# A change to a kernel

A Trainium2 kernel in raw Bass. Each change is traced through the code before it is run; then its result is given, and at the end why.

## The inputs

From the reference program:

~~~python
D_MODEL = 1024
BATCH = 1
SEQ = 1024
DEPTH = 1
DEC_BATCH = 8
DEC_SEQ = 4
PAST_LEN = 4096
PAGE_SIZE = 128
D_MIX = D_MODEL
HG_WIDTH = D_MIX // 2
HG_HEADS = 4
HG_DK = HG_WIDTH // HG_HEADS
HG_DV = HG_DK
HG_CHUNK = 64
NSA_WIDTH = D_MIX - HG_WIDTH
NSA_HEADS = 8
NSA_DK = NSA_WIDTH // NSA_HEADS
NSA_KV_HEADS = 2
NSA_GROUP = NSA_HEADS // NSA_KV_HEADS
CMP_STRIDE = 16
CMP_BLOCK = 32
CMP_PARTS = CMP_BLOCK // CMP_STRIDE
CMP_HIDDEN = 4 * NSA_DK
SLC_BLOCK = 64
SLC_TOPK = 16
WINDOW = 512
WIN_QBLOCK = 128
SLC_QBLOCK = 16
N_KV_SLOTS = 4
D_FF = 2816
CONV_W = 3
EPS = 1e-6
COL_KV = N_KV_SLOTS * NSA_KV_HEADS * NSA_DK
COL_WIN = 2 * NSA_KV_HEADS * NSA_DK
COL_GATE = 3 * NSA_HEADS
SPLITS = (HG_WIDTH, HG_WIDTH, HG_WIDTH, HG_WIDTH, NSA_WIDTH, COL_KV, COL_WIN, COL_GATE)
D_IN = 4 * HG_WIDTH + NSA_WIDTH + COL_KV + COL_WIN + COL_GATE
kernel_name = "hgrn2_nsa_convffn_hybrid_step"
_drawn_inputs = setup_inputs
def setup_inputs(seed: int = 0) -> dict:
    key = jax.random.key(seed)
    ks = jax.random.split(key, 24)
    f32 = jnp.float32
    nrm = lambda k, shape, scale=1.0: scale * jax.random.normal(k, shape, f32)
    n_pages = PAST_LEN // PAGE_SIZE
    n_used = DEC_BATCH * n_pages
    n_pool = n_used + n_used // 4
    win_len = min(WINDOW, PAST_LEN)
    page_table = jax.random.permutation(ks[3], n_pool)[:n_used].reshape(DEC_BATCH, n_pages).astype(jnp.int32)
    return {
        "x_prompt": nrm(ks[0], (BATCH, SEQ, D_MODEL)),
        "x_sample": nrm(ks[1], (DEC_BATCH, DEC_SEQ, D_MODEL)),
        "cache_nsa_kv": nrm(ks[2], (DEPTH, n_pool, PAGE_SIZE, N_KV_SLOTS, NSA_KV_HEADS, NSA_DK)),
        "cache_win_kv": nrm(ks[4], (DEPTH, DEC_BATCH, win_len, 2, NSA_KV_HEADS, NSA_DK)),
        "state_hgrn": nrm(ks[5], (DEPTH, DEC_BATCH, HG_HEADS, HG_DK, HG_DV), 0.3),
        "state_ffn_conv": nrm(ks[6], (DEPTH, DEC_BATCH, CONV_W - 1, D_FF)),
        "page_table": page_table,
        "norm1": 1.0 + nrm(ks[7], (DEPTH, D_MODEL), 0.05),
        "w_in": nrm(ks[8], (DEPTH, D_MODEL, D_IN), D_MODEL ** -0.5),
        "hg_lb_logits": nrm(ks[9], (DEPTH + 1, HG_WIDTH)),
        "hg_norm": 1.0 + nrm(ks[10], (DEPTH, HG_WIDTH), 0.05),
        "cmp_pe": nrm(ks[11], (DEPTH, 2, CMP_PARTS, CMP_STRIDE, NSA_DK), 0.5),
        "cmp_w1": nrm(ks[12], (DEPTH, 2, CMP_PARTS, CMP_STRIDE, NSA_DK, CMP_HIDDEN), (CMP_BLOCK * NSA_DK) ** -0.5),
        "cmp_w2": nrm(ks[13], (DEPTH, 2, CMP_HIDDEN, NSA_DK), CMP_HIDDEN ** -0.5),
        "w_out": nrm(ks[14], (DEPTH, D_MIX, D_MODEL), D_MIX ** -0.5),
        "norm2": 1.0 + nrm(ks[15], (DEPTH, D_MODEL), 0.05),
        "w_gate": nrm(ks[16], (DEPTH, D_MODEL, D_FF), D_MODEL ** -0.5),
        "w_val": nrm(ks[17], (DEPTH, D_MODEL, D_FF), D_MODEL ** -0.5),
        "conv_w": nrm(ks[18], (DEPTH, CONV_W, D_FF), CONV_W ** -0.5),
        "conv_b": nrm(ks[19], (DEPTH, D_FF), 0.02),
        "w_down": nrm(ks[20], (DEPTH, D_FF, D_MODEL), D_FF ** -0.5),
        "norm_f": 1.0 + nrm(ks[21], (D_MODEL,), 0.05),
    }
def setup_inputs(seed=0):
    import zlib
    import numpy as np
    out = dict(_drawn_inputs(seed))
    spreads = {}
    factors = {'conv_b': 5.743}
    for name, (base, spread) in spreads.items():
        noise = np.random.default_rng([zlib.crc32(name.encode()), seed]).standard_normal(out[name].shape)
        drawn = base * np.exp(spread * noise) if base else spread * noise
        out[name] = jnp.asarray(drawn.astype(out[name].dtype))
    for name, factor in factors.items():
        out[name] = (out[name] * factor).astype(out[name].dtype)
    return out
~~~

## The kernel

This version passes the check below. Parts that the changes do not touch are left out, as marked.

~~~python
from contextlib import ExitStack
import concourse.bass as bass
from concourse import mybir
F32 = mybir.dt.float32
F32R = mybir.dt.float32r
I32 = mybir.dt.int32
U32 = mybir.dt.uint32
ALU = mybir.AluOpType
ACT = mybir.ActivationFunctionType
AX = mybir.AxisListType
P = 128
D = 1024
KD = D // P
T = 1024
DB, DS = 8, 4
# ... lines 16 to 40 left out
    def __init__(self, eng, sem, base=0):
        self.eng, self.sem, self.base, self.n = eng, sem, base, 0
# ... lines 43 to 52 left out
    at = np.arange(P + DT)
# ... lines 54 to 74 left out
def project_in(nc, io, keep, scratch, consts_sb):
# ... lines 76 to 94 left out
    nth = [on_act[:n + 1].count(on_act[n]) for n in range(len(units))]
    after_fm = lambda j: len(FM) + j
    block_weights = [("tm", 5, 1), ("tm", 5, 3), ("tm", 5, 5), ("tm", 5, 7), ("tm", 6, 1), ("tm", 6, 3)]
    with ExitStack() as ctx:
        sb = lambda name, shape, dt=F32: ctx.enter_context(nc.sbuf_tensor(name, shape, dt))
        sem = lambda name: counted(ctx.enter_context(nc.semaphore(name)), consts_sb["used"][1])
        with ExitStack() as place:
# ... lines 102 to 136 left out
        w_in_s = consts_sb["soft"]["p1_w_in0"]
# ... lines 138 to 141 left out
        cached = consts_sb["soft"]["p1_cached"]
# ... lines 143 to 221 left out
        x_in3 = [consts_sb["soft"][f"p3_x_in{i}"] for i in range(2)]
        @block.gpsimd
        def _(pool):
            for j, (c, w) in enumerate(GROUPS):
# ... lines 226 to 235 left out
                if j == after_fm(5):
                    pool.wait_ge(hq_out, 16 * 3 * HH)
                    for k in range(2):
                        for q in range(2):
                            pool.dma_start(keep["w1"][:, :, k, q], io["cmp_w1"][0, k, q].rearrange("(s u) d h -> (u d) s h", u=2)
                                           ).then_inc(consts_sb["soft"]["p3_w1_in"], 16)
# ... lines 242 to 244 left out
        def _(act):
# ... lines 246 to 288 left out
            def block_weights_high(s):
                if s == 0:
                    act.wait_ge(consts_sb["soft"]["p3_w1_in"], 64)
# ... lines 292 to 438 left out
def prompt_attention(nc, io, keep, scratch, consts_sb):
# ... lines 440 to 490 left out
    with ExitStack() as ctx:
        sb = lambda name, shape, dt=F32: ctx.enter_context(nc.sbuf_tensor("a4_" + name, shape, dt))
        sem = lambda name: ctx.enter_context(nc.semaphore("p4_" + name))
        vv, kk, qs = keep["vv"], keep["kk"], keep["qs"]
        KT = [keep["KTa"], sb("KTb", [P, 2, 2, T], F32R)]
        Q = [keep["Qa"], sb("Qb", [P, R, T], F32R)]
# ... lines 497 to 519 left out
        t_ready, h_ready, l_ready, pv_ready = (sem(n) for n in ("t_ready", "h_ready", "l_ready", "pv_ready"))
# ... lines 521 to 537 left out
        def _(sp):
            for h in range(R):
# ... lines 540 to 542 left out
                if h == 1:
                    for b in range(DB // 2):
                        for g in range(NG):
                            tok = T + DS * (DB // 2 + b)
                            dst = scratch["o_mix"][tok:tok + DS, HGW + 256 * g:HGW + 256 * g + 256]
                            sp.dma_start(dst.rearrange("t (r d) -> t r d", d=DK), keep["ob"][32 * b + 16 * g:32 * b + 16 * g + 16, 1, :]
                                         ).then_inc(consts_sb["soft"]["p7_o_out"], 16)
            sp.wait_ge(consts_sb["soft"]["p7_o_out"], 256)
            sp.wait_ge(kT_ready, 4)
            sp.wait_ge(vL_ready, 2)
            for k in range(4):
                sp.dma_start(keep["w5a"][:, k], io["w_out"][0, k * P:(k + 1) * P, :]).then_inc(consts_sb["soft"]["p5_w_in0"], 16)
            for a in range(NG * NQ):
# ... lines 556 to 559 left out
                if a == NQ:
                    sp.wait_ge(s_ready, units[NU // 2].fill0)
                    for k in range(4):
                        sp.dma_start(keep["w5b"][:, k], io["w_out"][0, (4 + k) * P:(5 + k) * P, :]).then_inc(consts_sb["soft"]["p5_w_in1"], 16)
                if a == NQ + 4:
                    sp.wait_ge(qL_ready, R)
                    for t in range(2):
                        sp.wait_ge(oT_out[t], 16 * (NQ // 2 + 1))
                        rows = slice(t * P, t * P + P)
                        done = consts_sb["soft"][f"p5_front_in{t}"]
# ... lines 570 to 593 left out
        def _(act):
# ... lines 595 to 620 left out
            def high_of(u, k):
# ... lines 622 to 624 left out
                if u.pair and k == u.groups - 1:
                    if u.qt + u.g > 0:
                        act.wait_ge(pv_ready, pv_before[u.n - 2 if u.qt else u.n - 3])
                    nc.scalar.copy(PcH[:], src).then_inc(h_ready, 1)
                else:
                    if G >= 3:
                        act.wait_ge(pv_ready, pv_of_group[G - 3])
                    nc.scalar.copy(PTH[:, G % 3, :], src).then_inc(h_ready, 1)
            def upper_half(u):
                a = u.g * NQ + u.qt
                act.wait_ge(pv_ready, pv_before[u.n])
# ... lines 636 to 748 left out
        def _(pe):
# ... lines 750 to 800 left out
            def values(u, k):
# ... lines 802 to 818 left out
                last.then_inc(pv_ready, 1)
                if done and not u.pair:
                    nc.tensor.matmul(out, VC[:, 1, u.g, :], PcH[:], start=False, stop=False)
                    nc.tensor.matmul(out, VC[:, 1, u.g, :], PcL[:], start=False, stop=True).then_inc(pv_ready, 1)
# ... lines 823 to 843 left out
def project_out(nc, io, keep, scratch, consts_sb):
    ident, hf = consts_sb["ident"], keep["hf"]
    with ExitStack() as ctx:
        sb = lambda name, shape: ctx.enter_context(nc.sbuf_tensor("a5_" + name, shape, F32))
        sem = lambda name: ctx.enter_context(nc.semaphore("p5_" + name))
# ... lines 849 to 857 left out
        py = [ctx.enter_context(nc.psum_tensor(f"py{i}", [P, 512], F32)) for i in range(4)]
        th = [ctx.enter_context(nc.psum_tensor(f"th{i}", [P, 4, P], F32)) for i in range(2)]
        soft = consts_sb["soft"]
        w_in = [soft["p5_w_in0"], soft["p5_w_in1"]]
        wH_ready, wL_ready, oL_ready = sem("wH_ready"), sem("wL_ready"), sem("oL_ready")
        g2_in, x1_out = sem("g2_in"), [soft["p5_x1_out0"], soft["p5_x1_out1"]]
# ... lines 864 to 882 left out
        def arrived(eng, t):
            if t < FRONT:
                eng.wait_ge(soft[f"p5_front_in{t}"], 48)
# ... lines 886 to 888 left out
        def _(sp):
# ... lines 890 to 907 left out
            sp.dma_start(keep["raw"][:], io["w_gate"][0].rearrange("(k p) n -> p k n", p=P)[:, :, 0:2 * P]).then_inc(soft["p6_wu_in0"], 16)
# ... lines 909 to 938 left out
        def _(act):
# ... lines 940 to 957 left out
            for t in range(NT):
# ... lines 959 to 983 left out
                if t == 8:
                    act.wait_ge(y_ready, 2 * NT)
                    act.wait_ge(soft["p6_wu_in0"], 16)
# ... lines 987 to 1117 left out
def feed_forward(nc, io, keep, scratch, consts_sb):
# ... lines 1119 to 1172 left out
    with ExitStack() as ctx:
        sb = lambda name, shape, dt=F32: ctx.enter_context(nc.sbuf_tensor("a6_" + name, shape, dt))
        sem = lambda name: ctx.enter_context(nc.semaphore("p6_" + name))
# ... lines 1176 to 1178 left out
        with ExitStack() as views:
# ... lines 1180 to 1182 left out
            with ExitStack() as same:
# ... lines 1184 to 1190 left out
        S = sb("S", [P, 2, 4, P])
# ... lines 1192 to 1211 left out
        soft = consts_sb["soft"]
        wu_in = [soft[f"p6_wu_in{a}"] for a in range(2)]
        wd_in = [soft[f"p6_wd_in{i}"] for i in range(RING)]
        front_ready = [sem(f"front_in{j}") for j in range(NGR)]
        a_in = [None, soft["p6_a_in1"], soft["p6_a_in2"]]
# ... lines 1217 to 1740 left out
            for i in range(PIECES):
                n, g = i // NGR, i % NGR
                p, c = n // NQ, n % NQ
                pe.wait_ge(wdL_ready, i + 1)
                if c == 0:
                    pe.wait_ge(aL_ready, NGR * p + g + 1)
                if i == 0:
                    pe.wait_ge(kept, kept_at[LAST - 1, M4, 1])
                if i == NGR:
                    pe.wait_ge(added, len(by_dve))
                if g == 0 and n >= 2:
                    pe.wait_ge(yT_kept, n - 1)
                for o in range(2):
                    for j in range(2):
                        f = 2 * g + j
                        high, low = aH[p][:, f], aL[p][:, f]
                        for part, (w, a) in enumerate(((wdH, high), (wdH, low), (wdL, high))):
                            last = nc.tensor.matmul(acc(n, o), wd_slot(w, i)[:, j, P * o:P * o + P], a, start=(f + part == 0),
                                                    stop=(f == NF - 1 and part == 2))
                last.then_inc(w_used if g < NGR - 1 else d_ready, 1)
                if n >= 1 and g == 1:
                    turn_rows(n - 1)
                if n == 1 and g < 6:
                    turn_tails(g)
            turn_rows(UNITS - 1)
def forget(dve, used):
    nums = sorted(used)
    runs = [n for i, n in enumerate(nums) if i == 0 or nums[i - 1] != n - 1]
    ends = [n for i, n in enumerate(nums) if i + 1 == len(nums) or nums[i + 1] != n + 1]
    for a, b in zip(runs, ends):
        dve.sem_clear(range(a, b + 1))
def select(nc, io, keep, scratch, consts_sb):
    ident = consts_sb["ident"]
    z = scratch["z_tok"]
    NS = 8
    SEL = PAST
    NB = DB // 2
    ROWTOK = 16
    with ExitStack() as ctx:
        sb = lambda name, shape, dt=F32: ctx.enter_context(nc.sbuf_tensor("a5_" + name, shape, dt))
        sem = lambda name: counted(ctx.enter_context(nc.semaphore("p7_" + name)), consts_sb["used"][7])
        SX = [keep["room0"], keep["room1"]]
# ... lines 1783 to 1789 stand in the diff
        sb("kvc_room", [P, DB, 512])
        kvc = keep["kvc"]
        Kw = sb("Kw", [P, DB, 4, 256])
        PwT = sb("PwT", [P, 4, P])
        PnT = sb("PnT", [DS, 2, P])
        vn = sb("vn", [DS, DB, 2, P])
        new_tok, qblk, gates = keep["new_tok"], keep["qblk"], keep["gates_s"]
        knT = sb("knT", [P, 2, DT])
        wmask = sb("wmask", [P, 2 * DS])
        nmask = sb("nmask", [P, DS])
        gmask = sb("gmask", [P, 24])
        rowtok = sb("rowtok", [DT, 2, P])
        rowsum = sb("rowsum", [32, P])
        overlap = sb("overlap", [P, 2, 64])
        gprod = sb("gprod", [P, 2, 24])
        coef = sb("coef", [P, 2, 3, NG])
        Pc = sb("Pc", [P, 256])
        PcT = sb("PcT", [P, 2, 2, P])
        PcS = sb("PcS", [P, 2, 32])
        imp = sb("imp", [32, 62])
        top = sb("top", [32, 8])
        sel = sb("sel", [32, 64])
        c0 = sb("c0", [P, 64])
        sb("behind_c0", [P, 2, 64])
        bm = keep["bm"]
        bmm = sb("bmm", [P, 64])
        col = sb("col", [P, 2, 16])
        den = sb("den", [P, 2, 4])
        warm = sb("warm", [P, 1])
        ob = keep["ob"]
        vv, kk, KT, Q, V2, qs = keep["vv"], keep["kk"], keep["KTa"], keep["Qa"], keep["V2a"], keep["qs"]
        KCH, KCL, VC = keep["KCH"], keep["KCL"], keep["VC"]
        mask_in4, cmask_in4 = sb("mask_in4", [P, 2, P]), PwT[:].rearrange("p c (t n) -> p (c t) n", n=NCP)
        KwT.append(sb("KwT2", [P, 2, 512]))
        kcT_p, vc_p = keep["kcT_p"], keep["vc_p"]
        NBK = NCP - 1
        NQ = T // P
        tr = [ctx.enter_context(nc.psum_tensor(f"r_tr{i}", [P, 512], F32)) for i in range(2)]
        sw = [ctx.enter_context(nc.psum_tensor(f"r_sw{i}", [P, 512], F32)) for i in range(2)]
        sc = [ctx.enter_context(nc.psum_tensor(f"r_sc{i}", [P, 512], F32)) for i in range(2)]
        misc = ctx.enter_context(nc.psum_tensor("r_misc", [P, 512], F32))
        po = ctx.enter_context(nc.psum_tensor("r_po", [P, 512], F32))
        vn_in, rmask_in = sem("vn_in"), sem("rmask_in")
        front_in, blocks_front = consts_sb["soft"]["p7_front_in"], consts_sb["soft"]["p7_blocks_in"]
# ... lines 1834 to 1840 stand in the diff
        w_step, w_max, w_exp, pw_turned, pw_kept = (sem(n) for n in ("w_step", "w_max", "w_exp", "pw_turned", "pw_kept"))
        c_step, c_max, c_exp, c_done, pc_turned, pc_step, pc_kept, imp_ready, k_step, sel_ready, exp_ready = (sem(n) for n in (
            "c_step", "c_max", "c_exp", "c_done", "pc_turned", "pc_step", "pc_kept", "imp_ready", "k_step", "sel_ready", "exp_ready"))
        m_step, m_ready, x_ready, e_ready, pt_turned, pn_turned, pn_kept, pv_ready, side_ready, o_step, o_ready = (sem(n) for n in (
            "m_step", "m_ready", "x_ready", "e_ready", "pt_turned", "pn_turned", "pn_kept", "pv_ready", "side_ready", "o_step", "o_ready"))
        o_out = consts_sb["soft"]["p7_o_out"]
        pt_kept = [sem("pt_kept_dve"), sem("pt_kept_act")]
        kc_clear, kcH_ready, kc_ready = (sem(n) for n in ("kc_clear", "kcH_ready", "kc_ready"))
        mask_in, four_in = consts_sb["soft"]["p7_mask_in"], consts_sb["soft"]["p7_four_in"]
        a_kv_in, a_q_in = sem("a_kv_in"), [sem(f"a_q_in{h}") for h in range(R)]
        kT_ready, kH_ready, kL_ready, vH_ready, qH_ready = (sem("a_" + n) for n in (
            "kT_ready", "kH_ready", "kL_ready", "vH_ready", "qH_ready"))
        q_raw = lambda h: qs[h][0:DK, :] if h < 2 else Kw[0:DK, h - 2].rearrange("p c x -> p (c x)")
        block = ctx.enter_context(nc.Block())
        @block.gpsimd
        def _(pool):
            for dst, src in ((overlap, "c_overlap"), (rowsum, "c_rowsum"), (rowtok, "c_rowtok"), (gmask, "c_gmask")):
                pool.dma_start(dst[:], io[src]).then_inc(mask_in, 16)
            pool.dma_start(mask_in4[:, 0, :], io["c_causal"]).then_inc(four_in, 16)
            pool.dma_start(mask_in4[:, 1, :], io["c_older"]).then_inc(four_in, 16)
            pool.dma_start(cmask_in4, io["c_cmask"]).then_inc(four_in, 16)
        @block.sync
        def _(sp):
            sp.dma_start(nmask[:], io["c_rnmask"]).then_inc(rmask_in, 16)
            sp.dma_start(wmask[:], io["c_rwmask"]).then_inc(rmask_in, 16)
            def blocks_in(G):
                sp.dma_start(kvc[:, NB * G:NB * G + NB, :], scratch["kvc"][NB * G:NB * G + NB].rearrange("b p x -> p b x")).then_inc(kv_in[G], 16)
            def window_in(G):
# ... lines 1869 to 1877 stand in the diff
                    for g in range(NG):
                        tok = T + DS * (NB * G + b)
                        dst = scratch["o_mix"][tok:tok + DS, HGW + 256 * g:HGW + 256 * g + 256]
                        sp.dma_start(dst.rearrange("t (r d) -> t r d", d=DK), ob[32 * b + 16 * g:32 * b + 16 * g + 16, G, :]).then_inc(o_out, 16)
            def keys_in():
                for a in range(2):
                    sp.dma_start(kk[:, a].rearrange("p t g x -> p t (g x)"),
                                 z[0:T, 1280 + 256 * a:1408 + 256 * a].rearrange("(t p) x -> p t x", p=P)).then_inc(a_kv_in, 16)
                for a in range(2):
                    c = 1408 + 256 * a
                    sp.dma_start(vv[:, a], z[0:T, c:c + P].rearrange("(t p) x -> p t x", p=P)).then_inc(a_kv_in, 16)
            def queries_in(h):
                sp.dma_start(q_raw(h), scratch["q_T"][:, h, 0:T]).then_inc(a_q_in[h], 16)
            window_in(0)
# ... lines 1892 to 1909 stand in the diff
        def _(act):
            act.wait_ge(rs_step, 1)
            nc.scalar.activation(rs[:], rs[:], ACT.Sqrt).then_inc(rs_root, 1)
            act.wait_ge(front_in, 48)
            nc.scalar.activation(gates[:], gates[:], ACT.Sigmoid).then_inc(sig_ready, 1)
            nc.scalar.activation(keep["gates"][:], keep["gates_p"][:], ACT.Sigmoid)
            nc.scalar.activation(warm[:], ident[:, 0:1], ACT.Exp)
            def window_keys(G):
                for i in range(NB * G, NB * G + NB):
                    act.wait_ge(kw_turned, i + 1)
                    if i >= NB:
                        act.wait_ge(sw_ready, G)
                    nc.scalar.copy(KwT[i % NB // 2][:, i % 2, :], tr[i % 2][:]).then_inc(kw_kept, 1)
            def block_exps(G):
                act.wait_ge(c_max, G + 1)
                if G >= 1:
                    act.wait_ge(pc_turned, G)
                nc.scalar.activation(Pc[:, 0:NCD - 1], sc[G][:, 0:NCD - 1], ACT.Exp, bias=col[:, G, 0:1], scale=SCALE,
                                     accum_out=col[:, G, 1:2]).then_inc(c_exp, 1)
            def window_exps(G):
                act.wait_ge(w_max, G + 1)
                nc.scalar.activation(Sw[:, G, :], Sw[:, G, :], ACT.Exp, bias=col[:, G, 2:3], scale=SCALE,
                                     accum_out=col[:, G, 3:4]).then_inc(w_exp, 1)
            def probabilities(G):
                act.wait_ge(m_ready, G + 1)
                for i in range(4):
                    act.wait_ge(x_ready, 4 * G + i + 1)
                    n = SEL // 4 + (DS if i == 3 else 0)
                    piece = SX[G][:, SEL // 4 * i:SEL // 4 * i + n]
                    nc.scalar.activation(piece, piece, ACT.Exp, bias=col[:, G, 4:5], scale=SCALE, accum_out=den[:, G, i:i + 1]).then_inc(e_ready, 1)
            def turned(G):
                for i in range(1, 8, 2):
                    act.wait_ge(pt_turned, 8 * G + i + 1)
                    if G == 1 and i == 1:
                        act.wait_ge(pv_ready, NB)
                    nc.scalar.copy(PT[:, 4 * i:4 * i + 4, :].rearrange("p j r -> p (j r)"), tr[i % 2][:]).then_inc(pt_kept[1], 1)
            def compressed_high():
                act.wait_ge(kc_clear, 1)
                nc.scalar.copy(KCH[0:64, :, 0:NBK], kcT_p[:])
                nc.scalar.copy(KCH[64:128, :, 0:NBK], kcT_p[:])
                nc.scalar.copy(VC[0:NBK, 0, :, 0:DK], vc_p[:])
                nc.scalar.copy(VC[64:64 + NBK, 1, :, 0:DK], vc_p[:]).then_inc(kcH_ready, 1)
            def keys_high(e):
                act.wait_ge(kT_ready, e + 1)
                nc.scalar.mul(KT[:, 0, e // 2, 512 * (e % 2):512 * (e % 2) + 512], tr[e % 2][:], SCALE).then_inc(kH_ready, 1)
            def values_high(a):
                nc.scalar.copy(V2[:, a, :, 0:DK], vv[:, a, :, 0:DK]).then_inc(vH_ready, 1)
            def queries_high(h):
                act.wait_ge(pv_ready, 6)
                act.wait_ge(a_q_in[h], 16)
                nc.scalar.copy(Q[0:DK, h, :], q_raw(h)).then_inc(qH_ready, 1)
            compressed_high()
            block_exps(0)
            window_keys(0)
            probabilities(0)
            turned(0)
            window_exps(0)
            block_exps(1)
            probabilities(1)
            turned(1)
            for e in range(4):
                keys_high(e)
            for a in range(2):
                values_high(a)
            window_keys(1)
            window_exps(1)
            for h in range(R):
                queries_high(h)
        @block.vector
        def _(dve):
            forget(dve, consts_sb["used"][3])
            nc.vector.tensor_scalar(rs[:], rs[:], 1.0 / P, EPS, ALU.mult, ALU.add).then_inc(rs_step, 1)
            nc.vector.memset(sel[:], 1.0)
            nc.vector.memset(Pc[:, NCD - 1:NCD], 0.0)
            ws, cs, ms, ks, pcs, os = (Steps(dve, s) for s in (w_step, c_step, m_step, k_step, pc_step, o_step))
            hj = lambda x: x.rearrange("p (sa hj c) -> p sa hj c", hj=64, c=4)
            def blocks_maximum(G):
                dve.wait_ge(sc_ready, G + 1)
                nc.vector.tensor_tensor(SX[G][:, SEL:], sc[G][:, 256:256 + DS], nmask[:], ALU.add)
                ws(nc.vector.tensor_tensor(Sw[:, G, WIN:], sc[G][:, 260:260 + DS], wmask[:, DS:], ALU.add))
                cs(nc.vector.tensor_reduce(col[:, G, 0:1], sc[G][:, 0:NCD - 1], AX.X, ALU.max, negate=True))
                nc.vector.tensor_scalar(col[:, G, 0:1], col[:, G, 0:1], SCALE, None, ALU.mult).then_inc(c_max, 1)
            def window_maximum(G):
                dve.wait_ge(sw_ready, G + 1)
                nc.vector.tensor_copy(Sw[:, G, DS:WIN], sw[G][:, DS:])
                ws(nc.vector.tensor_tensor(Sw[:, G, 0:DS], sw[G][:, 0:DS], wmask[:, 0:DS], ALU.add))
                ws(nc.vector.tensor_reduce(col[:, G, 2:3], Sw[:, G, :], AX.X, ALU.max, negate=True))
                nc.vector.tensor_scalar(col[:, G, 2:3], col[:, G, 2:3], SCALE, None, ALU.mult).then_inc(w_max, 1)
            def normalize(G):
                dve.wait_ge(c_exp, G + 1)
                cs(nc.vector.reciprocal(col[:, G, 1:2], col[:, G, 1:2]))
                nc.vector.tensor_scalar(Pc[:, 0:NCD - 1], Pc[:, 0:NCD - 1], col[:, G, 1:2], None, ALU.mult).then_inc(c_done, 1)
            def fold(G):
                dve.wait_ge(pc_turned, G + 1)
# ... lines 2004 to 2031 left out
            def turned(G):
                for i in range(0, 8, 2):
                    dve.wait_ge(pt_turned, 8 * G + i + 1)
                    if G == 1 and i == 0:
                        dve.wait_ge(pv_ready, NB)
                    nc.vector.tensor_copy(PT[:, 4 * i:4 * i + 4, :].rearrange("p j r -> p (j r)"), tr[i % 2][:]).then_inc(pt_kept[0], 1)
# ... lines 2038 to 2047 left out
            def combine(G):
                dve.wait_ge(pv_ready, NB * (G + 1))
                dve.wait_ge(side_ready, G + 1)
                out = ob[:, G, :]
                for n, (k, x, c) in enumerate(((1, po, 0), (0, sc[G], 0), (2, sc[G], P))):
# ... lines 2053 to 2084 left out
            nc.vector.tensor_copy(knT[:].rearrange("p a t -> p (a t)"), po[:, 384:448]).then_inc(kn_kept, 1)
# ... lines 2086 to 2099 left out
            gs(nc.vector.tensor_tensor(gprod[:], po[:, 448:496].rearrange("p (a x) -> p a x", a=2), gmask[:].unsqueeze(1).to_broadcast([P, 2, 24]), ALU.mult))
# ... lines 2101 to 2124 left out
        def _(pe):
            def window(G):
                pe.wait_ge(kw_in[G], 16 * NB)
                for b in range(NB * G, NB * G + NB):
                    if b >= NB * G + 2:
# ... lines 2130 to 2133 left out
            def window_score(G):
                pe.wait_ge(kw_kept, NB * G + NB)
                for b in range(NB * G, NB * G + NB):
                    r = 32 * (b % NB)
                    last = nc.tensor.matmul(sw[G][r:r + 32, :], qblk[:, b, :], KwT[b % NB // 2][:, b % 2, :], start=True, stop=True)
                last.then_inc(sw_ready, 1)
            def small_scores(G):
# ... lines 2141 to 2144 left out
                for b in range(NB * G, NB * G + NB):
                    r = 32 * (b % NB)
                    nc.tensor.matmul(sc[G][r:r + 32, 0:256], qblk[:, b, :], kvc[:, b, 0:256], start=True, stop=True)
                for a in range(2):
                    for b in range(NB * G, NB * G + NB):
                        r = 32 * (b % NB)
                        last = nc.tensor.matmul(sc[G][r:r + 32, 256 + DS * a:260 + DS * a], qblk[:, b, :], knT[:, a, DS * b:DS * b + DS], start=True, stop=True)
                last.then_inc(sc_ready, 1)
            def choose(G):
                pe.wait_ge(c_done, G + 1)
                for t in range(2):
                    last = nc.tensor.transpose(misc[:, P * t:P * t + P], Pc[:, P * t:P * t + P], ident[:])
                last.then_inc(pc_turned, 1)
            def importance(G):
                pe.wait_ge(pc_kept, G + 1)
                for t in range(2):
                    last = nc.tensor.matmul(misc[0:32, 256:320], PcS[:, t, :], overlap[:, t, :], start=(t == 0), stop=(t == 1))
                last.then_inc(imp_ready, 1)
            def expand(G):
                pe.wait_ge(sel_ready, G + 1)
                nc.tensor.matmul(misc[:, 320:384], rowsum[:], sel[:], start=True, stop=True).then_inc(exp_ready, 1)
            def window_turn(G):
                pe.wait_ge(w_exp, G + 1)
                for c in range(4):
                    nc.tensor.transpose(sw[G][:, c * P:(c + 1) * P], Sw[:, G, c * P:(c + 1) * P], ident[:])
                nc.tensor.transpose(sc[G][0:DS, 384:512], Sw[:, G, WIN:], ident[:]).then_inc(pw_turned, 1)
            def turn(G):
                for i in range(8):
                    pe.wait_ge(e_ready, 4 * G + i // 2 + 1)
                    if i >= 2:
                        pe.wait_ge(pt_kept[i % 2], 4 * G + i // 2)
                    else:
                        pe.wait_ge(kw_kept, NB)
                    for j in range(4):
                        last = nc.tensor.transpose(tr[i % 2][:, P * j:P * j + P], SX[G][:, P * (4 * i + j):P * (4 * i + j) + P], ident[:])
                    last.then_inc(pt_turned, 1)
                nc.tensor.transpose(sc[G][0:DS, 256:384], SX[G][:, SEL:], ident[:]).then_inc(pn_turned, 1)
            def ready(G):
                pe.wait_ge(pt_kept[0], 4 * G + 4)
                pe.wait_ge(pt_kept[1], 4 * G + 4)
                pe.wait_ge(pn_kept, G + 1)
                if G == 0:
                    pe.wait_ge(vn_in, 32)
                else:
# ... lines 2189 to 2201 stand in the diff
                        last = nc.tensor.matmul(po[r, 0:P], PnT[:, 0, r], vn[:, NB * G + b, 0, :], start=False, stop=True)
                last.then_inc(pv_ready, 1)
            def side_values(G):
                pe.wait_ge(pw_kept, G + 1)
                rows = [(b, slice(32 * (b % NB), 32 * (b % NB) + 32)) for b in range(NB * G, NB * G + NB)]
                for t in range(2):
                    for b, r in rows:
                        nc.tensor.matmul(sc[G][r, 0:P], PcT[:, G, t, r], kvc[:, b, 256 + P * t:256 + P * t + P], start=(t == 0), stop=(t == 1))
                for c in range(4):
                    for b, r in rows:
                        nc.tensor.matmul(sc[G][r, P:2 * P], PwT[:, c, r], Kw[:, b, c, P:2 * P], start=(c == 0), stop=False)
                for b, r in rows:
                    last = nc.tensor.matmul(sc[G][r, P:2 * P], PnT[:, 1, r], vn[:, b, 1, :], start=False, stop=True)
                last.then_inc(side_ready, 1)
            def turn_keys(e):
                if e == 0:
                    pe.wait_ge(a_kv_in, 64)
                elif e >= 2:
                    pe.wait_ge(kL_ready, e - 1)
                for b in range(4):
                    for d in range(2):
                        last = nc.tensor.matmul(tr[e % 2][DK * d:DK * d + DK, b * P:(b + 1) * P], kk[:, e // 2, 4 * (e % 2) + b, 0, :], ident[:], start=True, stop=True)
                last.then_inc(kT_ready, 1)
            pe.wait_ge(front_in, 48)
            for a in range(2):
                last = nc.tensor.transpose(po[:, 384 + DT * a:384 + DT * a + DT], new_tok[:, 256 * a:256 * a + P], ident[0:DT, 0:DT])
            last.then_inc(kn_ready, 1)
            pe.wait_ge(kn_kept, 1)
            small_scores(0)
            choose(0)
            pe.wait_ge(mask_in, 64)
            importance(0)
            expand(0)
            pe.wait_ge(sig_ready, 1)
            for G in range(2):
                last = nc.tensor.matmul(po[:, 448 + 24 * G:472 + 24 * G], rowtok[:, G, :], gates[:], start=True, stop=True)
            last.then_inc(g_ready, 1)
            window(0)
            window_score(0)
            turn(0)
            pe.wait_ge(g_kept, 1)
            ready(0)
            values(0, 0)
# ... lines 2245 to 2268 left out
def compress_and_scan(nc, io, keep, scratch, consts_sb):
# ... lines 2270 to 2272 left out
    NS = 8
# ... lines 2274 to 2279 left out
    with ExitStack() as ctx:
        sb = lambda name, shape, dt=F32: ctx.enter_context(nc.sbuf_tensor("a3_" + name, shape, dt))
        sem = lambda name: counted(ctx.enter_context(nc.semaphore("p3_" + name)), consts_sb["used"][3])
# ... lines 2283 to 2316 left out
        S = sb("S", [P, 2, P])
# ... lines 2318 to 2328 left out
        x_in = [consts_sb["soft"][f"p3_x_in{i}"] for i in range(3)]
# ... lines 2330 to 2342 left out
        sx_in0, sx_in1 = (consts_sb["soft"][f"p7_sx_in{i}"] for i in range(2))
# ... lines 2344 to 2364 left out
        LAST = NS * NU
        PAIRS = NS * DB
# ... lines 2367 to 2446 left out
        def _(sp):
# ... lines 2448 to 2470 left out
            def values(j):
                u, i = j // 4, j % 4
                sp.wait_ge(x_in[j % 3], 32 * (j // 3 + 1))
                sp.dma_start(scratch["v_s"][u // 4, i, :, u % 4], X[j % 3][:, :, :, 384:512]).then_inc(v_out[j % 3], 16)
# ... lines 2475 to 2481 left out
            def first_scores():
# ... lines 2483 to 2488 left out
                for b in range(DB // 2):
                    sp.dma_start(keep["room0"][32 * b:32 * b + 32, 0:PAST].rearrange("r (s x) -> r s x", s=NS),
                                 scratch["s_x"][b].rearrange("s r x -> r s x")).then_inc(sx_in0, 16)
            def second_scores():
# ... lines 2493 to 2498 left out
                for b in range(DB // 2):
                    sp.dma_start(keep["room1"][32 * b:32 * b + 32, 0:PAST].rearrange("r (s x) -> r s x", s=NS),
                                 scratch["s_x"][DB // 2 + b].rearrange("s r x -> r s x")).then_inc(sx_in1, 16)
            def third_values():
# ... lines 2503 to 2505 left out
                sp.dma_start(keep["room2"][:], scratch["v_s"][0, 2]).then_inc(consts_sb["soft"]["p7_v_in2"], 16)
            def first_values(c):
                sp.wait_ge(mm_ready, (2 * (PAIRS + 6), 2 * LAST)[c])
                sp.dma_start(keep["V7"][c][:], scratch["v_s"][0, c]).then_inc(consts_sb["soft"][f"p7_v_in{c}"], 16)
            def first_blocks():
# ... lines 2511 to 2513 left out
                sp.dma_start(keep["kvc"][:, 0:DB // 2], scratch["kvc"][0:DB // 2].rearrange("b p x -> p b x")
                             ).then_inc(consts_sb["soft"]["p7_blocks_in"], 16)
# ... lines 2516 to 2531 left out
            for dst, src in ((keep["new_tok"][:], z[T:TOK, 1280:1792]), (keep["gates_s"][:], z[T:TOK, 1792:1816]),
                             (keep["gates_p"][:], z[0:T, 1792:1816].rearrange("(t p) n -> p t n", p=P))):
                sp.dma_start(dst, src).then_inc(consts_sb["soft"]["p7_front_in"], 16)
# ... lines 2535 to 2537 left out
            for at in range(LAST):
                u, s = at // NS, at % NS
                if at == NS:
# ... lines 2541 to 2586 left out
        def _(act):
# ... lines 2588 to 2605 left out
            def hidden(u, k):
                act.wait_ge(mm_ready, 2 * (NS * u + NS - 1) + k + 1)
# ... lines 2608 to 2629 left out
            def high_parts(at, k):
                u, s = at // NS, at % NS
# ... lines 2632 to 2646 left out
            act.wait_ge(consts_sb["soft"]["p3_w1_in"], 64)
            for s in range(SPLIT, NS):
# ... lines 2649 to 2652 left out
            for at in range(LAST):
                u, s = at // NS, at % NS
# ... lines 2655 to 2658 left out
                for k in range(2):
                    if at + 1 < LAST:
                        high_parts(at + 1, k)
                    if s == NS - 1:
# ... lines 2663 to 2671 left out
        def _(dve):
# ... lines 2673 to 2737 left out
            def low_parts(at, k):
                u, s = at // NS, at % NS
# ... lines 2740 to 2754 left out
            def queries(u):
                if u >= 2:
                    dve.wait_ge(s_ready, NS * (u - 1))
# ... lines 2758 to 2764 left out
            for s in range(SPLIT, NS):
# ... lines 2766 to 2791 left out
            for at in range(LAST):
                u, s = at // NS, at % NS
# ... lines 2794 to 2829 left out
        def _(pe):
            def turn(at, kind):
                u, s = at // NS, at % NS
# ... lines 2833 to 2848 left out
            def project(at, k):
                u, s = at // NS, at % NS
# ... lines 2851 to 2854 left out
                for m in range(2 if u < DB else 1):
                    out = ph[2 * k + m][:].rearrange("p (g n) -> p g n", g=NG)
                    for q in range(2):
                        for part, (w, x) in enumerate(((w1H, XTH), (w1L, XTH), (w1H, XTL))):
                            flags = {"start": s + q + part == 0, "stop": s == NS - 1 and q == 1 and part == 2}
# ... lines 2860 to 2869 left out
            def score(at):
                u, s = at // NS, at % NS
# ... lines 2872 to 2908 left out
            def bias_rows():
                for s in range(NS):
                    if s >= SPLIT:
                        pe.wait_ge(w1L_ready, s - SPLIT + 1)
                    for k, row in enumerate((hg, st)):
                        for q in range(2):
                            for part, w in enumerate((w1H, w1L)):
                                last = nc.tensor.matmul(row[0:2, 0:256], pe2[:, 16 * k + 8 * q + s, :], w[:, s, k, q, :],
                                                        start=(q + s + part == 0), stop=(q == 1 and s == NS - 1 and part == 1))
# ... lines 2918 to 2986 left out
            for at in range(LAST):
                u, s = at // NS, at % NS
# ... lines 2989 to 3023 left out
def hybrid_step(nc, io):
    with ExitStack() as ctx:
        sb = lambda name, shape: ctx.enter_context(nc.sbuf_tensor(name, shape, F32))
        scratch = {
            "z_tok": nc.dram_tensor("z_tok", [TOK, 1816], F32).ap(),
            "q_T": nc.dram_tensor("q_T", [64, NH, TOK], F32).ap(),
            "x1": nc.dram_tensor("x1", [TOK, D], F32).ap(),
            "o_T": nc.dram_tensor("o_T", [HGW, T], F32).ap(),
            "o_mix": nc.dram_tensor("o_mix", [TOK, D], F32).ap(),
            "s_x": nc.dram_tensor("s_x", [DB, 8, 32, 512], F32).ap(),
            "v_s": nc.dram_tensor("v_s", [2, 4, P, DB // 2, 2, 4, P], F32).ap(),
            "a_T": nc.dram_tensor("a_T", [FF // P, P, TOK], F32).ap(),
            "hq": nc.dram_tensor("hq", [3, HH, P, TOK], F32).ap(),
            "kvc": nc.dram_tensor("kvc", [DB, P, 512], F32).ap(),
        }
        consts = {"ident": sb("ident", [P, P]), "in": ctx.enter_context(nc.semaphore("ident_in"))}
# ... lines 3040 to 3044 left out
        consts["soft"] = {n: ctx.enter_context(nc.semaphore(n)) for n in (
# ... lines 3046 to 3049 left out
        keep = {"hg_ss": sb("hg_ss", [P, NT, HH])}
        with ExitStack() as mid:
            keep["kcT_p"] = mid.enter_context(nc.sbuf_tensor("kcT_p", [DK, NG, NCP - 1], F32))
            keep["vc_p"] = mid.enter_context(nc.sbuf_tensor("vc_p", [NCP - 1, NG, DK], F32))
            with ExitStack() as views:
# ... lines 3055 to 3057 left out
            with ExitStack() as later:
                with ExitStack() as raw:
                    keep["room0"] = raw.enter_context(nc.sbuf_tensor("room0", [P, PAST + DS], F32))
                    keep["room1"] = raw.enter_context(nc.sbuf_tensor("room1", [P, PAST + DS], F32))
                    keep["room2"] = raw.enter_context(nc.sbuf_tensor("room2", [P, DB // 2, 2, 4, P], F32))
                keep["X"] = [later.enter_context(nc.sbuf_tensor(f"X{i}", [P, 2, 4, 512], F32)) for i in range(2)]
                later.enter_context(nc.sbuf_tensor("behind_X", [P, 16], F32))
                with ExitStack() as raw:
                    keep["w1"] = raw.enter_context(nc.sbuf_tensor("w1", W1_SHAPE, F32))
                keep["w1L"], keep["w1H"] = (later.enter_context(nc.sbuf_tensor(n, W1_SHAPE, F32R)) for n in ("w1L", "w1H"))
            with ExitStack() as views:
                views.enter_context(nc.sbuf_tensor("before_kvc", [P, 32816], F32))
                keep["kvc"] = views.enter_context(nc.sbuf_tensor("kvc_front", [P, DB, 512], F32))
            keep["V7"] = []
            for i, before in enumerate((18384, 26576)):
                with ExitStack() as views:
                    views.enter_context(nc.sbuf_tensor(f"before_V{i}", [P, before], F32))
                    keep["V7"].append(views.enter_context(nc.sbuf_tensor(f"V7_{i}", [P, DB // 2, 2, 4, P], F32)))
            with ExitStack() as views:
                views.enter_context(nc.sbuf_tensor("before_tail", [P, 51560], F32))
                keep["qblk"] = views.enter_context(nc.sbuf_tensor("qblk", [P, DB, 32], F32))
                keep["new_tok"] = views.enter_context(nc.sbuf_tensor("new_tok", [DT, 512], F32))
                keep["gates_s"] = views.enter_context(nc.sbuf_tensor("gates_s", [DT, 24], F32))
                keep["gates_p"] = views.enter_context(nc.sbuf_tensor("gates_p", [P, NT - 1, 24], F32))
            with ExitStack() as low:
                keep["qn"] = low.enter_context(nc.sbuf_tensor("qn", [64, NH, TOK], F32))
                keep["qh"] = low.enter_context(nc.sbuf_tensor("qh", [P, HH, TOK], F32))
                keep["fg"] = low.enter_context(nc.sbuf_tensor("fg", [P, HH, TOK], F32))
                project_in(nc, io, keep, scratch, consts)
            compress_and_scan(nc, io, keep, scratch, consts)
            with ExitStack() as both:
                at = lambda stack, name, shape, dt=F32: stack.enter_context(nc.sbuf_tensor(name, shape, dt))
                with ExitStack() as views:
                    keep["vv"] = at(views, "vv", [P, 2, NT - 1, P])
                    keep["kk"] = at(views, "kk4", [P, 2, NT - 1, 2, DK])
                    at(views, "behind_kk", [P, DS])
                    keep["KTa"] = at(views, "KTa", [P, 2, 2, T], F32R)
                    at(views, "behind_KTa", [P, DS])
                    keep["Qa"] = at(views, "Qa", [P, R, T], F32R)
                with ExitStack() as views:
                    keep["w5a"] = at(views, "w5a", [P, 4, D])
                at(both, "room0_place", [P, PAST + DS])
                at(both, "room1_place", [P, PAST + DS])
                with ExitStack() as views:
                    keep["w5b"] = at(views, "w5b", [P, 4, D])
# ... lines 3103 to 3108 stand in the diff
                keep["KCH"], keep["KCL"] = (at(both, n, [P, NG, NCP], F32R) for n in ("KCH", "KCL"))
                keep["mask"], keep["cmask"] = at(both, "mask", [P, 2, P], F32R), at(both, "cmask", [P, (NT - 1) * NCP], F32R)
                keep["eye"], keep["gates"] = at(both, "eye", [P, P], F32R), at(both, "gates4", [P, NT - 1, 24])
                keep["ob"] = at(both, "ob7", [P, 2, DK])
                select(nc, io, keep, scratch, consts)
                prompt_attention(nc, io, keep, scratch, consts)
        with ExitStack() as high:
            at = lambda stack, name, shape, dt=F32: stack.enter_context(nc.sbuf_tensor(name, shape, dt))
            HW = TOK // 4
            with ExitStack() as views:
                keep["y_rows0"], keep["junk"] = at(views, "y_rows0", [P, 3, D]), at(views, "junk", [P, QW])
            with ExitStack() as views:
                keep["raw1"] = at(views, "raw_odd", [P, KD, 2 * P])
                keep["U"] = [at(views, f"U{i}", [P, 2 + T + DB * (2 + DS)]) for i in range(2)]
            with ExitStack() as views:
                at(views, "hf0_place", [P, KD, 2 * HW])
                keep["C"] = [at(views, f"C{i}", [P, TOK]) for i in range(2)]
                keep["wdL"] = at(views, "wdL", [P, 4, 512], F32R)
            hf = keep["hf"] = at(high, "hf", [P, 2, KD, 2 * HW])
            with ExitStack() as views:
                keep["aT02"] = at(views, "aT02", [P, FF // P, PW])
            with ExitStack() as views:
                keep["aL02"] = at(views, "aL02", [P, FF // P, PW], F32R)
            b0a = at(high, "b0a", [P, 4, 2, 4, HW], F32R)
            with ExitStack() as front:
                keep["conv_rows"] = at(front, "conv_rows", [P, FF])
            keep["raw"] = at(high, "raw", [P, KD, 2 * P])
            with ExitStack() as views:
                keep["wdH"] = at(views, "wdH", [P, 4, 512], F32R)
            b0b = at(high, "b0b", [P, 1, 2, 4, HW], F32R)
            at(high, "behind_b0b", [P, 8])
            with ExitStack() as views:
                keep["ring"] = [at(views, f"ring{i}", [P, 2, 4, P], F32R) for i in range(4)]
            with ExitStack() as views:
                keep["y_rows1"] = at(views, "y_rows1", [P, 3, D])
            keep["oH"] = at(high, "oH", [P, 2, KD, P], F32R)
            keep["oL"] = at(high, "oL", [P, 2, KD, P], F32R)
            keep["cw"] = at(high, "cw", [P, FF // P, 4 + 2 * DB])
            keep["b"] = {(0, m): b0a[:, m] if m < 4 else b0b[:, 0] for m in range(5)}
            keep["quarter"] = lambda c, k, side: hf[:, c, 4 * k:4 * k + 4, HW * side:HW * side + HW]
            keep["BH"] = lambda c, m: keep["b"][c, m][:, 0]
            keep["BL"] = lambda c, m: keep["b"][c, m][:, 1]
            project_out(nc, io, keep, scratch, consts)
# ... lines 3152 to 3177 left out
~~~

## The check

Each version is built for the chip and then run in the instruction-level simulator with its race detector on. The run must end, and the outputs must be finite and agree with the reference within bounds. A version can fail by a data race, a semaphore race, a deadlock, NaN or inf, wrong values, a read of memory that it has not written, or a refusal by the build. The simulator fills memory that was never written with NaN and refuses most reads of bytes that still belong to an earlier tile.

## Change 1, to the kernel above

~~~diff
--- before.py
+++ after.py
@@ -1783,7 +1783,10 @@
         sb("V0_place", [P, NB, 2, 4, P])
         PT = sb("PT", [P, 2 * ROWTOK, P])
         sb("V1_place", [P, NB, 2, 4, P])
-        V = keep["V7"] + [keep["room2"]]
+        V = keep["V7"] + [keep["room2"], keep["V3"]]
+        v_room = (0, 1, 2, 3, 0, 1, 2, 0)
+        v_fill = [v_room[:c + 1].count(v_room[c]) for c in range(NS)]
+        v_freed = {4: 1, 5: 2, 6: 3, 7: 5}
         KwT = [sb("KwT", [P, 2, 512])]
         Sw = sb("Sw", [P, 2, WIN + DS])
         sb("behind_Sw", [P, 88])
@@ -1834,7 +1837,7 @@
         kv_in, kw_in = ([sem(f"{n}{i}") for i in range(2)] for n in ("kv_in", "kw_in"))
         rs_step, rs_root = sem("rs_step"), sem("rs_root")
         rs = keep["hg_ss"]
-        v_in = [consts_sb["soft"][f"p7_v_in{i}"] for i in range(3)]
+        v_in = [consts_sb["soft"][f"p7_v_in{i}"] for i in range(3)] + [sem("v_in3")]
         kn_ready, kn_kept, sig_ready, g_ready, g_step, g_kept = (sem(n) for n in (
             "kn_ready", "kn_kept", "sig_ready", "g_ready", "g_step", "g_kept"))
         kw_turned, kw_kept, sw_ready, sc_ready = (sem(n) for n in ("kw_turned", "kw_kept", "sw_ready", "sc_ready"))
@@ -1869,9 +1872,9 @@
                 for b in range(NB * G, NB * G + NB):
                     sp.dma_start(Kw[:, b], io["cache_win_kv"][0, b].rearrange("(c p) s g d -> p c (s g d)", p=P)).then_inc(kw_in[G], 16)
             def values_in(c):
-                if c >= 3:
-                    sp.wait_ge(pv_ready, c - 2)
-                sp.dma_start(V[c % 3][:], scratch["v_s"][c // 4, c % 4]).then_inc(v_in[c % 3], 16)
+                if c in v_freed:
+                    sp.wait_ge(pv_ready, v_freed[c])
+                sp.dma_start(V[v_room[c]][:], scratch["v_s"][c // 4, c % 4]).then_inc(v_in[v_room[c]], 16)
             def out(G):
                 sp.wait_ge(o_ready, G + 1)
                 for b in range(NB):
@@ -1892,18 +1895,18 @@
             for a in range(2):
                 sp.dma_start(vn[:, :, a, :], z[T:TOK, 1408 + 256 * a:1408 + 256 * a + P].rearrange("(b t) n -> t b n", t=DS)).then_inc(vn_in, 16)
             blocks_in(1)
+            values_in(3)
             window_in(1)
-            values_in(3)
             sp.wait_ge(pn_turned, 1)
             keys_in()
+            for c in (4, 5, 6):
+                values_in(c)
+            sp.wait_ge(pv_ready, NB)
             for h in range(2):
                 queries_in(h)
-            values_in(4)
-            values_in(5)
             sp.wait_ge(side_ready, 1)
             for h in range(2, R):
                 queries_in(h)
-            values_in(6)
             out(0)
             values_in(7)
         @block.scalar
@@ -2189,13 +2192,13 @@
                     pe.wait_ge(o_ready, G)
             def values(G, i):
                 c = 4 * G + i
-                pe.wait_ge(v_in[c % 3], 16 * (c // 3 + 1))
+                pe.wait_ge(v_in[v_room[c]], 16 * v_fill[c])
                 for t in range(4):
                     for h in range(2):
                         n = 2 * (4 * i + t) + h
                         for b in range(NB):
                             r = slice(32 * b, 32 * b + 32)
-                            last = nc.tensor.matmul(po[r, 0:P], PT[:, n, r], V[c % 3][:, b, h, t, :], start=(n == 0), stop=False)
+                            last = nc.tensor.matmul(po[r, 0:P], PT[:, n, r], V[v_room[c]][:, b, h, t, :], start=(n == 0), stop=False)
                 if i == 3:
                     for b in range(NB):
                         r = slice(32 * b, 32 * b + 32)
@@ -3103,6 +3106,8 @@
                 at(both, "room2_place", [P, DB // 2, 2, 4, P])
                 with ExitStack() as views:
                     keep["o_front"], keep["x_front"] = (at(views, n, [P, 2, D]) for n in ("o_front", "x_front"))
+                with ExitStack() as views:
+                    keep["V3"] = at(views, "V7_3", [P, DB // 2, 2, 4, P])
                 keep["qs"] = [at(both, f"qs{i}", [P, T]) for i in range(2)]
                 keep["V2a"] = at(both, "V2a", [P, 2, NT - 1, P], F32R)
                 keep["VC"] = at(both, "VC", [P, 2, NG, P], F32R)
~~~

### Trace

1. The diff, in order.
 - Hunk 1: `V` gains a fourth room `keep["V3"]`; `v_room`, `v_fill` and `v_freed` are new tables.
 - Hunk 2: `v_in` gains a fourth semaphore, `v_in3`.
 - Hunk 3: `values_in` picks room, wait and semaphore from the tables.
 - Hunk 4: the SP order changes. `values_in(3)` moves before `window_in(1)`; fills 4, 5, 6 follow `keys_in()`; a wait `pv_ready >= NB` precedes `queries_in(0..1)`.
 - Hunk 5: PE `values` waits and reads by room.
 - Hunk 6: `V7_3` is a view opened after `room2_place`, closed before `qs`.

2. The tables. `v_room = (0,1,2,3,0,1,2,0)` gives `v_fill = [1,1,1,1,2,2,2,3]`. Fill 4 reuses room 0, last read by values call 0, so it needs `pv_ready` 1. Fill 5 needs 2, fill 6 needs 3. Fill 7 reuses room 0 after call 4, so it needs 5. All equal `v_freed`. PE waits are 16 on each first fill, 32 for c = 4, 5, 6 and 48 for c = 7. Each refill is issued only after PE passed the previous count, so two fills never mix in one count. The tables hold on the DMA side.

3. Where does V3 lie? Measured in fp32 words from the base of `both`: `room0_place` is 0..4100, `room1_place` 4104..8204, `room2_place` 8208..12304. V3 takes 4*2*4*128 = 4096 words, 12304..16400. `qs` takes 2*1024 = 2048 words, and `V2a` 2*8*128 = 2048, so V3 covers exactly `qs` and `V2a` and stops at `VC`. The view adds no lasting space. `V7_0` starts at 18384, clear of it.

4. Can a write to `qs` or `V2a` hit V3 before `values(0, 3)` has read it? `queries_in(0)` and `queries_in(1)` sit behind `sp.wait_ge(pv_ready, NB)`, which is 4, the increment of `values(0, 3)`. `values_high` writes `V2` on ACT after `turned(1)`, whose `if G == 1 and i == 1` branch waits `pv_ready >= NB`. Both printed writers are ordered. Whether a left-out DVE line fills other columns of `V2` early is not printed, and nothing rests on it. The first write under the name V3 is the DMA of fill 3, and PE waits `v_in3 >= 16` before reading. `o_front` and `x_front` belong to the later phase.

5. Does SP's new order hang? Fills 0 to 3 and `window_in(1)` are issued before any new wait, and `keys_in()` follows `pn_turned >= 1`, posted at the end of `turn(0)`. Fills 4, 5, 6 wait for `pv_ready` 1, 2, 3, and the next wait wants 4. Calls 0 to 3 of `values` need only `v_in` of fills 0 to 3, already issued. `out(0)` waits `o_ready >= 1`, then fill 7 waits `pv_ready >= 5`; call 4 needs fill 4, issued earlier. Part of the PE order is left out, but no cycle appears in the printed lines.

6. Which other names share the rooms whose occupants changed? In the first `views` stack of `both`: `vv` is 0..2048, `kk4` 2048..4096, `behind_kk` up to 4100, `KTa` 4104..8200, `behind_KTa` up to 8204, and `Qa` is R*T = 4*1024 words, 8208..12304. So `Qa` is exactly room 2. Earlier, `room2` in `raw` follows `room0` and `room1` at 8208 as well, so `V[2]` and `Q` are the same bytes.

7. When is room 2 last read? Before the change `c % 3` put fills 2 and 5 there; the last read was values call 5, and its increment brings `pv_ready` to 6. After the change `v_room` puts fills 2 and 6 there. Call 6, `values(1, 2)`, is now the last reader, and its increment brings `pv_ready` to 7.

8. Who writes `Q`? ACT runs `queries_high(h)`: `act.wait_ge(pv_ready, 6)`, `act.wait_ge(a_q_in[h], 16)`, then `nc.scalar.copy(Q[0:DK, h, :], q_raw(h))`. The diff does not alter that 6. It matched the old last reader exactly and is one short of the new one.

9. Run by hand for h = 0. PE finishes `values(1, 1)` and `pv_ready` becomes 6. `a_q_in[0]` was started on SP right after `pv_ready` reached 4, so it can be complete. ACT writes partitions 0..63, words 8208..9232. PE's `values(1, 2)` needs `v_in[2] >= 32`, where fill 6 went out once `pv_ready` reached 3, so that wait need not hold it back. Its matmuls read `V[2][:, b, h, t, :]` on all 128 partitions; b = 0 occupies those same 1024 words. For h = 1, 2, 3 the copy lands on the blocks b = 1, 2, 3.

10. Could another wait order the two? The ACT entries before `queries_high` are `window_keys(1)` and `window_exps(1)`, leaning on `kw_turned`, `sw_ready` and `w_max` of group 1. They would cover the read only if PE placed `window_score(1)` behind `values(1, 2)`, and that order is in left-out lines. The explicit 6 would have no use under such an order, since it would already be implied. `a_q_in[2]` and `a_q_in[3]` depend on `side_ready >= 1`, a group 0 event, and `a_q_in[0]` only on `pv_ready` 4. PE's `values(1, 2)` waits for nothing from `qH_ready` in its printed lines. The Trainium architecture page states that engines run in parallel and synchronize only through semaphores, so ACT's write and PE's read stay unordered.

11. Is fill 6 itself safe against `Q`? Its DMA starts at `pv_ready >= 3`, and `pv_ready` 6 stands for fills up to 5 only. By `pv_ready` alone, DMA write against ACT write on room 2 would be a second unordered pair, with the same cause.

12. Remaining places. `KTa` lies on room 1 of the scores, with `keys_high` behind `turned(1)`, and the diff does not move that. The operands of the new matmuls are fp32 SBUF views shaped like the old ones. `v_in3` is one more semaphore, and the total cannot be formed from the lines.

13. Weighing: the room tables, V3's footprint and SP's order hold. The stale `pv_ready` 6 in `queries_high` leaves ACT's write of `Qa` unordered with PE's read of fill 6 in the same bytes. Wrong probabilities-times-values could follow, but the race detector should meet the overlap first. The forecast is a data race; the one doubt is the unprinted PE order.

Verdict before the run: it fails with a data race (chance of passing: 7 in 100).

### Result

The version failed with a data race.

~~~text
RaceCondition: Single-core race (core 0)
WRITE(Qa) without proper synchronization with prior op READ(room2) which is PE instruction #6662, but this WRITE is only synchronized with PE instructions through #6661.
Prior Instruction I-14033 :  PE Matmult wait:S[p7_v_in2]>=32 out=[dt.float32@r_po_set:[[512, 32], [1, 128]]] in=[dt.float32@room2_set:[[4096, 128], [1, 128]], dt.float32@a5_PT_set+2048:[[4096, 128], [1, 32]]] start_tensor_calc=False stop_tensor_calc=False tile_size=(128, 32) tile_position=(0, 0) 
Current Instruction I-13318 : ACT TensorCopy wait:S[p7_a_q_in0]>=16 out=[dt.float32r@Qa_set:[[4096, 64], [1, 1024]]] in=[dt.float32@qs0_set:[[1024, 64], [1, 1024]]]  update:S[p7_a_qH_ready]++1
~~~

## Trying a fix

Steps 8 and 9 found this fault: ACT's copy into `Qa`, released by `pv_ready` 6 and `a_q_in[0]`, is not ordered after PE #6662, the `values(1, 2)` read of `room2` behind `p7_v_in2` 32. That count must be 7.

~~~diff
--- before.py
+++ after.py
@@ -1959,5 +1959,5 @@
                 nc.scalar.copy(V2[:, a, :, 0:DK], vv[:, a, :, 0:DK]).then_inc(vH_ready, 1)
             def queries_high(h):
-                act.wait_ge(pv_ready, 6)
+                act.wait_ge(pv_ready, 7)
                 act.wait_ge(a_q_in[h], 16)
                 nc.scalar.copy(Q[0:DK, h, :], q_raw(h)).then_inc(qH_ready, 1)
~~~

Count 7 is posted by the last matmul of `values(1, 2)`, after PE has waited for fill 6, so both accesses to room 2 precede the copy. No printed line before that increment depends on `qH_ready`, and fill 6 waits only for `pv_ready` 3, so a deadlock is unlikely. The remaining risk is a left-out writer of `V2` or `Q` that overlaps V3 or room 2, which the first race could have hidden. Chance of passing: 83 in 100.

The patched version passed the check.

The pass confirms `pv_ready` 7: it puts `queries_high` behind the last read of room 2 and, through PE's wait, behind fill 6's write. `pv_ready` counts whole calls of `values`, so 7 is the smallest count that covers this read; ACT's copies give up their overlap with `values(1, 2)`. SP also passes `pn_turned` 1 before fill 6, but PE posts that in `turn(0)`, ahead of every call of `values`, so `pv_ready` 3 already implies it. The patched version was not run on a chip.

## Why change 1 failed

A wait that frees a room for an alias must cover that room's last reader. The `v_room` table moved room 2's last reader from call 5 to call 6, while `queries_high` kept its count. In the original kernel `c % 3` made call 5 the last reader, and 6 protected the same line.

The Trainium skill, page "Trainium Architecture — The Big Picture", states that engines run in parallel and synchronize only through semaphores, so a chip could overwrite values under the matmuls and give wrong sample outputs; this was not run on a chip.

The trace in hindsight. The forecast was right. Steps 6 to 9 decided it, and they hold. Step 4's "nothing rests on it" was too strong: V3 covers `V2a`, so a left-out early write of `V2` could clash with fill 3 or be overwritten by it. The safety of V3 rested on that, and the pass of the patched version speaks against such a write. Step 10 rested partly on left-out PE order and on an inference from the purpose of the explicit 6; the message settles that doubt, since ACT was ordered only through #6661. Step 11's second pair, fill 6's DMA write against the `Qa` write, is not named by the message; the patched version orders it in any case, because 7 implies PE's wait on `v_in[2]`.

To carry over. When a ring of buffers is remapped, recount the last reader of each room and compare it with every wait that releases those bytes to an alias under another name, including waits on engines that the diff does not touch.
